# A change to a kernel

A Trainium2 kernel in Tile. Each change is traced through the code before it is run; then its result is given, and at the end why.

## The inputs

From the reference program:

~~~python
D_MODEL = 1024
BATCH = 1
SEQ = 1024
DEPTH = 2
N_MIXERS = 2
EXPAND = 2
D_INNER = EXPAND * D_MODEL
A_CHUNK = 128
A_GROUPS = 8
A_GROUP_DIM = D_INNER // A_GROUPS
B_HEADDIM = 64
B_HEADS = D_INNER // B_HEADDIM
B_GROUPS = 8
B_HEADS_PER_GROUP = B_HEADS // B_GROUPS
B_STATE = 128
B_CONV = 4
B_CHUNK = 128
B_GN = B_GROUPS * B_STATE
B_CONV_DIM = D_INNER + 2 * B_GN
B_IN_DIM = D_INNER + B_CONV_DIM + B_HEADS
N_A_LAYERS = (DEPTH + 1) // N_MIXERS
N_B_LAYERS = DEPTH // N_MIXERS
NORM_EPS = 1e-6
LN_EPS = 1e-5
kernel_name = "hybrid_sgu_ssd_interleaved"
_drawn_inputs = setup_inputs
def setup_inputs(seed: int = 0) -> dict:
    key = jax.random.key(seed)
    ks = jax.random.split(key, 20)
    f32 = jnp.float32
    nA, nB = N_A_LAYERS, N_B_LAYERS
    x = jax.random.normal(ks[0], (BATCH, SEQ, D_MODEL), f32)
    norm_w = 1.0 + 0.02 * jax.random.normal(ks[1], (DEPTH, D_MODEL), f32)
    final_norm_w = 1.0 + 0.02 * jax.random.normal(ks[2], (D_MODEL,), f32)
    a_w_in = jax.random.normal(ks[3], (nA, D_MODEL, 3 * D_INNER), f32) * D_MODEL ** -0.5
    a_ln_w = 1.0 + 0.02 * jax.random.normal(ks[4], (nA, D_INNER), f32)
    a_ln_b = 0.02 * jax.random.normal(ks[5], (nA, D_INNER), f32)
    a_w_s = jax.random.normal(ks[6], (nA, A_GROUPS, A_CHUNK, A_CHUNK), f32) * A_CHUNK ** -0.5
    a_b_s = 1.0 + 0.1 * jax.random.normal(ks[7], (nA, A_GROUPS, A_CHUNK), f32)
    a_w_out = jax.random.normal(ks[8], (nA, D_INNER, D_MODEL), f32) * D_INNER ** -0.5
    b_w_in = jax.random.normal(ks[9], (nB, D_MODEL, B_IN_DIM), f32) * D_MODEL ** -0.5
    b_conv_w = jax.random.normal(ks[10], (nB, B_CONV, B_CONV_DIM), f32) * B_CONV ** -0.5
    b_conv_b = 0.02 * jax.random.normal(ks[11], (nB, B_CONV_DIM), f32)
    dt0 = jnp.exp(jax.random.uniform(ks[12], (nB, B_HEADS), f32, np.log(1e-3), np.log(1e-1)))
    b_dt_bias = dt0 + jnp.log(-jnp.expm1(-dt0))
    b_a_log = jnp.log(jax.random.uniform(ks[13], (nB, B_HEADS), f32, 1.0, 16.0))
    b_d_skip = 1.0 + 0.1 * jax.random.normal(ks[14], (nB, B_HEADS), f32)
    b_norm_w = 1.0 + 0.02 * jax.random.normal(ks[15], (nB, D_INNER), f32)
    b_w_out = jax.random.normal(ks[16], (nB, D_INNER, D_MODEL), f32) * D_INNER ** -0.5
    return {"x": x, "norm_w": norm_w, "final_norm_w": final_norm_w,
            "a_w_in": a_w_in, "a_ln_w": a_ln_w, "a_ln_b": a_ln_b, "a_w_s": a_w_s, "a_b_s": a_b_s,
            "a_w_out": a_w_out,
            "b_w_in": b_w_in, "b_conv_w": b_conv_w, "b_conv_b": b_conv_b, "b_dt_bias": b_dt_bias,
            "b_a_log": b_a_log, "b_d_skip": b_d_skip, "b_norm_w": b_norm_w, "b_w_out": b_w_out}
def setup_inputs(seed=0):
    import zlib
    import numpy as np
    out = dict(_drawn_inputs(seed))
    spreads = {}
    factors = {'final_norm_w': 2.783,
     'a_ln_w': 7.191,
     'a_ln_b': 6.761,
     'b_conv_b': 3.19,
     'b_norm_w': 4.342}
    for name, (base, spread) in spreads.items():
        noise = np.random.default_rng([zlib.crc32(name.encode()), seed]).standard_normal(out[name].shape)
        drawn = base * np.exp(spread * noise) if base else spread * noise
        out[name] = __import__('jax').numpy.asarray(drawn.astype(out[name].dtype))
    for name, factor in factors.items():
        out[name] = (out[name] * factor).astype(out[name].dtype)
    return out
~~~

## The kernel

This version passes the check below. Parts that the changes do not touch are left out, as marked.

~~~python
from contextlib import ExitStack
import concourse.bass as bass
import concourse.tile as tile
from concourse import mybir
from concourse.masks import make_identity
from concourse._compat import with_exitstack
F32 = mybir.dt.float32
F32R = mybir.dt.float32r
AF = mybir.ActivationFunctionType
ALU = mybir.AluOpType
PSUM = bass.MemoryType.PSUM
DRAM = bass.MemoryType.DRAM
P = 128
T = 1024
D = 1024
DI = 2048
NT = T // P
KD = D // P
KI = DI // P
G = 8
NH = 32
NORM_EPS = 1e-6
LN_EPS = 1e-5
# ... lines 24 to 46 left out
):
# ... lines 48 to 50 left out
    a_w_in, a_w_out = a_w_in[0], a_w_out[0]
    b_w_in, b_w_out = b_w_in[0], b_w_out[0]
    cst = ctx.enter_context(tc.tile_pool(name="cst", bufs=1))
    sb = ctx.enter_context(tc.tile_pool(name="sb", bufs=1))
    ps = ctx.enter_context(tc.tile_pool(name="ps", bufs=1, space=PSUM))
    dr = ctx.enter_context(tc.tile_pool(name="dr", bufs=1, space=DRAM))
    def s8(shape, name, dt=F32):
        return sb.tile(shape, dt, name=name, tag="s8", bufs=16)
    def q4(shape, name):
        return sb.tile(shape, F32, name=name, tag="q4", bufs=6)
    def k2(shape, name, dt=F32):
        return sb.tile(shape, dt, name=name, tag="k2", bufs=3)
    def k1(shape, name):
        return sb.tile(shape, F32, name=name, tag="k1", bufs=3)
    def tiny(shape, name):
        return sb.tile(shape, F32, name=name, tag="tiny", bufs=8)
    def wr(shape, name="wr"):
        return sb.tile(shape, F32, name=name, tag="wr", bufs=4)
    def wh(shape):
        return sb.tile(shape, F32R, name="wh", tag="wh", bufs=3)
    def wl(shape):
        return sb.tile(shape, F32R, name="wl", tag="wl", bufs=3)
    def acc2(name):
        return ps.tile([P, 2, 512], F32, name=name, tag="acc2", bufs=ACC2)
    def sm(name):
        return ps.tile([P, 512], F32, name=name, tag="sm", bufs=8 - 2 * ACC2)
    def split(hi, lo, src):
        nc.scalar.copy(out=hi, in_=src)
        nc.vector.tensor_tensor(out=lo, in0=src, in1=hi.bitcast(F32), op=ALU.subtract)
    def load_w(srcs, kt, name):
        n = sum(s.shape[1] for s in srcs)
        raw = wr([P, kt, n])
        o = 0
        for s in srcs:
            w = s.shape[1]
            nc.sync.dma_start(out=raw[:, :, o:o + w], in_=s.rearrange("(k p) n -> p k n", p=P))
            o += w
        hi, lo = wh([P, kt, n]), wl([P, kt, n])
        split(hi, lo, raw)
        return hi, lo
    def mm3(o, l, r, start, stop):
        nc.tensor.matmul(out=o, lhsT=l[0], rhs=r[0], start=start, stop=False)
        nc.tensor.matmul(out=o, lhsT=l[0], rhs=r[1], start=False, stop=False)
        nc.tensor.matmul(out=o, lhsT=l[1], rhs=r[0], start=False, stop=stop)
    def rsqrt(dst, src, scale, eps, n, rows=P):
        v = tiny([P, 8], "rv")[:rows, :n]
        r = tiny([P, 8], "rr")[:rows, :n]
        u = tiny([P, 8], "ru")[:rows, :n]
        nc.vector.tensor_scalar(v, src, scale, eps, ALU.mult, ALU.add)
        nc.gpsimd.tensor_tensor(r, v, mhalf[:rows, :n], ALU.pow)
        nc.vector.tensor_tensor(u, r, r, ALU.mult)
        nc.vector.tensor_tensor(u, u, v, ALU.mult)
        nc.vector.tensor_scalar(u, u, -0.5, 1.5, ALU.mult, ALU.add)
        nc.vector.tensor_tensor(dst, r, u, ALU.mult)
    ident = cst.tile([P, P], F32, name="ident")
    make_identity(nc, ident)
    ones = cst.tile([P, P], F32, name="ones")
    nc.vector.memset(ones, 1.0)
    mask = cst.tile([P, P], F32, name="mask")
    nc.gpsimd.affine_select(out=mask, in_=ones, pattern=[[1, P]], compare_op=ALU.is_ge,
                            fill=0.0, base=0, channel_multiplier=-1)
    mhalf = cst.tile([P, 8], F32, name="mhalf")
    nc.vector.memset(mhalf, -0.5)
    def row_norm(row):
        sq = acc2("junk").rearrange("p a b -> p (a b)")
        ss = tiny([P, 8], "ss")
        nc.scalar.activation(sq, row, AF.Square, accum_out=ss[:, 0:1])
        rs = tiny([P, 8], "rs")
        rsqrt(rs[:, 0:1], ss[:, 0:1], 1.0 / D, NORM_EPS, 1)
        return rs
    def norm_rows_T(row, nwb, H, t):
        rs = row_norm(row)
        nc.vector.scalar_tensor_tensor(row, row, rs[:, 0:1], nwb, ALU.mult, ALU.mult)
        th, tt = t // 4, t % 4
        for kh in range(2):
            tp = sm("tp")
            for k in range(4):
                kk = kh * 4 + k
                nc.tensor.transpose(out=tp[:, k * P:(k + 1) * P], in_=row[:, kk * P:(kk + 1) * P],
                                    identity=ident)
            hi, lo = H[kh][th]
            split(hi[:, :, tt * P:(tt + 1) * P], lo[:, :, tt * P:(tt + 1) * P],
                  tp.rearrange("p (k t) -> p k t", k=4))
    nwb = [k2([P, 512], "nwb") for _ in range(2)]
    xr = x.rearrange("(c p) d -> c p d", p=P)
    HS = {n: (s8([P, 4, 512], "hh", F32R), s8([P, 4, 512], "hl", F32R))
          for n in ("A11", "A12", "A22", "S1", "S2", "S3", "S4")}
    class Block:
        def __init__(self, W, token_major, done, eng=nc.vector):
            self.W, self.token_major, self.done, self.eng = W, token_major, done, eng
            self.b, self.Y, self.acc = {}, {}, {}
        def load(self, kh, j):
            r = wr([P, 4, 256])
            nc.sync.dma_start(out=r, in_=self.W(kh, j).rearrange("(k p) n -> p k n", p=P))
            self.b[kh, j] = r
        def prep(self, n):
            b, TT = self.b, self.eng.tensor_tensor
            if n == 1:
                src = b[0, 0]
            elif n == 2:
                src = b[1, 0]
            elif n == 4:
                self.t1 = q4([P, 4, 256], "t1")
                self.t2 = q4([P, 4, 256], "t2")
                TT(out=self.t1, in0=b[0, 1], in1=b[0, 0], op=ALU.subtract)
                TT(out=self.t2, in0=b[1, 1], in1=self.t1, op=ALU.subtract)
                TT(out=b[1, 0], in0=self.t2, in1=b[1, 0], op=ALU.subtract)
                src = b[1, 0]
            elif n == 6:
                src = self.t2
            elif n == 7:
                TT(out=b[0, 1], in0=b[1, 1], in1=b[0, 1], op=ALU.subtract)
                src = b[0, 1]
            elif n == 5:
                src = self.t1
            else:
                src = b[1, 1]
            h_, l_ = wh([P, 4, 256]), wl([P, 4, 256])
            split(h_, l_, src)
            self.Y[n] = (h_, l_)
        def mm(self, n, i):
            Xh, Xl = HS[("A11", "A12", "S4", "A22", "S1", "S2", "S3")[n - 1]]
            Y = self.Y[n]
            if n not in self.acc:
                self.acc[n] = acc2("acc")
            acc = self.acc[n][:, i]
            if self.token_major:
                for j in range(2):
                    s = slice((2 * i + j) * P, (2 * i + j + 1) * P)
                    for k in range(4):
                        mm3(acc[:, j * 256:(j + 1) * 256], [Xh[:, k, s], Xl[:, k, s]], [y_[:, k, :] for y_ in Y],
                            k == 0, k == 3)
            else:
                m = slice(i * P, (i + 1) * P)
                for k in range(4):
                    mm3(acc, [y_[:, k, m] for y_ in Y], [Xh[:, k, :], Xl[:, k, :]], k == 0, k == 3)
            self.post(n, i, acc)
        def post(self, n, i, a):
            TT = nc.vector.tensor_tensor
# ... lines 190 to 205 left out
            elif n == 3:
                self.done("C12", i, a, self.u2[:, i])
        def run(self):
            for kh, j in ((0, 0), (1, 0), (0, 1), (1, 1)):
                self.load(kh, j)
            for n in (1, 2, 4, 6, 7, 5, 3):
                self.prep(n)
                for i in range(2):
                    self.mm(n, i)
    v_d = [dr.tile([P, NT, 256], F32, name=f"v_d{g}") for g in range(G)]
    stats = cst.tile([P, NT, G, 6], F32, name="stats")
    def v_block(gp, eng=nc.vector):
        def done(name, i, a, b):
            th, j = int(name[1]) - 1, int(name[2]) - 1
            g = 2 * gp + j
            vt = k2([P, 2, 256], "vt")
            vf = vt.rearrange("p a b -> p (a b)")
            if name == "C21":
                nc.vector.tensor_tensor(out=vf, in0=b, in1=a, op=ALU.subtract)
            else:
                nc.vector.tensor_tensor(out=vf, in0=a, in1=b, op=ALU.add)
            t0 = th * 4 + 2 * i
            for q in range(2):
                nc.vector.bn_stats(out=stats[:, t0 + q, g, :], in_=vt[:, q, :])
            nc.sync.dma_start(out=v_d[g][:, t0:t0 + 2, :], in_=vt)
        def W(kh, j):
            c = 2 * DI + (2 * gp + j) * 256
            return a_w_in[kh * 512:(kh + 1) * 512, c:c + 256]
        return Block(W, True, done, eng)
    blk0 = v_block(0, nc.gpsimd)
    F = {}
    def tokens(ts_, rows):
        ss = tiny([P, 8], "ss")
        n = len(ts_)
        for i in range(n):
            junk = acc2("junk").rearrange("p a b -> p (a b)")
            nc.scalar.activation(junk, rows[i], AF.Square, accum_out=ss[:, i:i + 1])
        rs = tiny([P, 8], "rs")
        rsqrt(rs[:, 0:n], ss[:, 0:n], 1.0 / D, NORM_EPS, n)
        for i, t in enumerate(ts_):
            th, tt = t // 4, t % 4
            sl = slice(tt * P, (tt + 1) * P)
            def put(name, src):
                hi, lo = HS[name]
                split(hi[:, :, sl], lo[:, :, sl], src)
            f = rows[i].rearrange("p (h k t) -> p h k t", h=2, k=4)
            F[t] = f
            tps = []
            for kh in range(2):
                xh = rows[i][:, kh * 512:(kh + 1) * 512]
                nc.vector.scalar_tensor_tensor(xh, xh, rs[:, i:i + 1], nwb[kh], ALU.mult, ALU.mult)
                tp = sm("tp")
                for k in range(4):
                    nc.tensor.transpose(out=tp[:, k * P:(k + 1) * P], in_=xh[:, k * P:(k + 1) * P], identity=ident)
                nc.scalar.copy(out=f[:, kh], in_=tp.rearrange("p (k t) -> p k t", k=4))
            for kh in range(2):
                if th == 0 or kh == 1:
                    put(f"A{th + 1}{kh + 1}", f[:, kh])
            if th == 1:
                f0 = F[tt]
                PT = nc.gpsimd.tensor_tensor
                PT(out=f[:, 1], in0=f[:, 0], in1=f[:, 1], op=ALU.add)
                PT(out=f[:, 0], in0=f0[:, 0], in1=f[:, 0], op=ALU.subtract)
                nc.vector.tensor_tensor(out=f0[:, 0], in0=f[:, 1], in1=f0[:, 0], op=ALU.subtract)
                put("S2", f0[:, 0])
                PT(out=f0[:, 1], in0=f0[:, 1], in1=f0[:, 0], op=ALU.subtract)
                put("S3", f[:, 0])
                put("S1", f[:, 1])
                put("S4", f0[:, 1])
    xps = []
    for pr in range(2):
        xp = s8([P, 2, D], "xp")
        xps.append(xp)
        for j in range(2):
            nc.sync.dma_start(out=xp[:, j, :], in_=xr[2 * pr + j])
        if pr == 0:
            for h in range(2):
# ... lines 283 to 308 left out
    tp = sm("tp")
    nc.tensor.transpose(out=tp[:, 0:P], in_=prow, identity=ident)
    nc.tensor.transpose(out=tp[:, P:P + 80], in_=prow2[:80, :], identity=ident[:80, :80])
    par = cst.tile([P, 208], F32, name="par")
    nc.scalar.copy(out=par, in_=tp[:, 0:208])
# ... lines 314 to 316 left out
    bnw = lambda c: par[:, 160 + c:161 + c]
    convb = lambda c: par[:, 176 + c:177 + c]
    for gp in range(G // 2):
        if gp:
            v_block(gp).run()
        if gp == 1:
# ... lines 323 to 328 left out
            wcT_d = dr.tile([P, G, P], F32, name="wcT_d")
            addb_d = dr.tile([P, G, 2, P], F32, name="addb_d")
# ... lines 331 to 346 left out
    mv = cst.tile([P, NT, 2], F32, name="mv")
    for t in range(NT):
        nc.vector.bn_aggr(out=mv[:, t, :], in_=stats[:, t])
    vr = cst.tile([P, NT], F32, name="vr")
    rsqrt(vr, mv[:, :, 1], 1.0, LN_EPS, NT)
    y_d = []
    for g in range(G):
        v = s8([P, NT, 256], "v")
        nc.sync.dma_start(out=v, in_=v_d[g])
        mw = sb.tile([P, 3, P], F32, name="mw", tag="mw", bufs=1)
# ... lines 357 to 362 left out
        def done_zu(name, i, a, b):
            th, j = int(name[1]) - 1, int(name[2]) - 1
            ym = y[:, i, th * 512:(th + 1) * 512]
            TT = nc.vector.tensor_tensor
            if j == 0:
                if name == "C11":
                    TT(out=ym, in0=a, in1=b, op=ALU.add)
                else:
                    TT(out=ym, in0=b, in1=a, op=ALU.subtract)
                nc.scalar.activation(ym, ym, AF.Silu)
            else:
                TT(out=b, in0=a, in1=b, op=ALU.add)
                TT(out=ym, in0=b, in1=ym, op=ALU.mult)
        Block(lambda kh, j: a_w_in[kh * 512:(kh + 1) * 512, j * DI + g * 256:j * DI + (g + 1) * 256],
              False, done_zu).run()
        for m in range(2):
            c = g * 2 + m
            for th in range(2):
                mx = sm("mx")
                for q in range(4):
                    nc.tensor.matmul(out=mx[:, q * P:(q + 1) * P], lhsT=v[:, th * 4 + q, m * P:(m + 1) * P],
                                     rhs=mw[:, 0, :], start=True, stop=True)
                tmp = k2([P, 4, P], "mxs")
                nc.vector.scalar_tensor_tensor(
                    tmp, mx.rearrange("p (a b) -> p a b", a=4), lnw(c),
                    mw[:, 1 + m, :].unsqueeze(1).broadcast_to([P, 4, P]), ALU.mult, ALU.add)
                yv = y[:, m, th * 512:(th + 1) * 512].rearrange("p (a b) -> p a b", a=4)
                nc.vector.tensor_tensor(out=yv, in0=tmp, in1=yv, op=ALU.mult)
        yd = dr.tile([P, 2, T], F32, name=f"y_d{g}")
        y_d.append(yd)
        nc.sync.dma_start(out=yd, in_=y)
    def load_act(src, th, scale):
        R = []
        for kq in range(4):
            raw = s8([P, 4, 512], "yraw")
            for j in range(2):
                nc.sync.dma_start(
                    out=raw[:, 2 * j:2 * j + 2, :],
                    in_=src[2 * kq + j][:, :, th * 512:(th + 1) * 512])
            if scale is not None:
                scale(raw, kq, th)
            hi = s8([P, 4, 512], "yh", F32R)
            lo = s8([P, 4, 512], "yl", F32R)
            split(hi, lo, raw)
            R.append((hi, lo))
        return R
    def out_gemm(R, w, nb, acc, kcs):
        for kc in kcs:
            W = load_w([w[kc * 256:(kc + 1) * 256, nb * 512:(nb + 1) * 512]], 2, "wo")
            for tt in range(4):
                for k in range(2):
                    kk = kc * 2 + k
                    l = [m[:, kk % 4, tt * P:(tt + 1) * P] for m in R[kk // 4]]
                    r = [m[:, k, :] for m in W]
                    mm3(acc[tt // 2][:, tt % 2, :], l, r, kk == 0, kk == KI - 1)
    def out_evac(acc, res, nb, rows):
        for tt in range(4):
            t = tt
            xs = k2([P, 512], "res")
            nc.sync.dma_start(out=xs, in_=res(tt)[:, nb * 512:(nb + 1) * 512])
            nc.vector.tensor_tensor(out=rows[tt][:, nb * 512:(nb + 1) * 512], in0=acc[tt // 2][:, tt % 2, :],
                                    in1=xs, op=ALU.add)
    h1_d = [dr.tile([P, D], F32, name=f"h1_d{t}") for t in range(NT)]
    nwb = q4([P, D], "nwb")
    nc.sync.dma_start(out=nwb, in_=norm_w[1, :].partition_broadcast(P))
    H2 = None
    for th in range(2):
        R = load_act(y_d, th, None)
        rp = [s8([P, 2, D], "h1") for _ in range(2)]
        rows = [rp[i // 2][:, i % 2, :] for i in range(4)]
        for nb in range(2):
            acc = [acc2("ao") for _ in range(2)]
            out_gemm(R, a_w_out, nb, acc, range(8))
            out_evac(acc, lambda tt: xr[th * 4 + tt], nb, rows)
        if th == 0:
            H2 = [[None, None], [None, None]]
        for kh in range(2):
            H2[kh][th] = (s8([P, 4, 512], "h2", F32R), s8([P, 4, 512], "h2", F32R))
        for tt in range(4):
            t = th * 4 + tt
            nc.sync.dma_start(out=h1_d[t], in_=rows[tt])
            norm_rows_T(rows[tt], nwb, H2, t)
    hv = cst.tile([P, 4], F32, name="hv")
    nc.sync.dma_start(out=hv[0:32, 0:1], in_=b_dt_bias[0].rearrange("(h o) -> h o", o=1))
    for q in range(4):
        nc.sync.dma_start(out=hv[q * 32:(q + 1) * 32, 1:2], in_=b_a_log[0].rearrange("(h o) -> h o", o=1))
    dsk = cst.tile([P, 16], F32, name="dsk")
    dskv = b_d_skip[0].rearrange("(c f) -> f c", f=2)
    for f in range(2):
        nc.sync.dma_start(out=dsk[f * 64:(f + 1) * 64, :], in_=dskv[f].partition_broadcast(64))
    nA = hv[:, 2:3]
    nc.scalar.activation(nA, hv[:, 1:2], AF.Exp)
    nc.vector.tensor_scalar(nA, nA, -1.0, None, ALU.mult)
    c0 = DI + DI + 2048
    raw = wr([P, 8, 32])
    nc.sync.dma_start(out=raw, in_=b_w_in[:, c0:c0 + 32].rearrange("(k p) n -> p k n", p=P))
    wdh, wdl = wh([P, 8, 32]), wl([P, 8, 32])
    split(wdh, wdl, raw)
    dtw = s8([P, 8, 256], "dtw")
    dtr = dtw[:, 0, :]
    for th in range(2):
        pd = sm("pd")
        for k in range(8):
            mm3(pd[0:32, :], [m[:, k, :] for m in (wdh, wdl)], [m[:, k % 4, :] for m in H2[k // 4][th]],
                k == 0, k == 7)
        for j in range(2):
            q = th * 2 + j
            nc.scalar.activation(dtr[q * 32:(q + 1) * 32, :], pd[0:32, j * 256:(j + 1) * 256], AF.Identity,
                                 bias=hv[0:32, 0:1])
    e_, s_, s2, p_ = (dtw[:, i, :] for i in range(1, 5))
    V = nc.vector
    V.scalar_tensor_tensor(e_, dtr, -1.0, dtr, ALU.mult, ALU.min)
    nc.scalar.activation(e_, e_, AF.Exp)
    V.tensor_scalar(s_, e_, 2.0, None, ALU.add)
    V.reciprocal(s_, s_)
    V.tensor_tensor(s_, s_, e_, ALU.mult)
    V.tensor_tensor(s2, s_, s_, ALU.mult)
    V.tensor_scalar(p_, s2, 1.0 / 17, None, ALU.mult)
    for k in range(7, 0, -1):
        V.scalar_tensor_tensor(p_, p_, 1.0 / (2 * k + 1), s2, ALU.add, ALU.mult)
    V.scalar_tensor_tensor(p_, p_, 1.0, s_, ALU.add, ALU.mult)
    V.tensor_scalar(s2, dtr, 0.0, None, ALU.max)
    dt = dtr
    V.scalar_tensor_tensor(dt, p_, 2.0, s2, ALU.mult, ALU.add)
    cs = dtw[:, 5, :]
    dA = dtw[:, 1, :]
    V.tensor_scalar(dA, dt, nA, None, ALU.mult)
    for j in range(2):
        V.tensor_tensor_scan(cs[:, j * P:(j + 1) * P], ones, dA[:, j * P:(j + 1) * P], 0.0, ALU.mult, ALU.add)
    ecs = dtw[:, 2, :]
    nc.scalar.activation(ecs, cs, AF.Exp)
    dte = dtw[:, 3, :]
    for j in range(2):
        V.tensor_scalar(dte[:, j * P:(j + 1) * P], cs[:, j * P:(j + 1) * P], cs[:, j * P + P - 1:j * P + P], -1.0,
                        ALU.subtract, ALU.mult)
    nc.scalar.activation(dte, dte, AF.Exp)
    cs_d = dr.tile([8, NH, P], F32, name="cs_d")
    ecs_d = dr.tile([8, NH, P], F32, name="ecs_d")
    dec_d = dr.tile([8, NH], F32, name="dec_d")
    for q in range(4):
        rs_ = slice(q * 32, (q + 1) * 32)
        for sc, src in ((cs_d, cs), (ecs_d, ecs)):
# ... lines 505 to 512 left out
    for i, src in enumerate((dt, dte, cs)):
        tp = sm("tp")
        for j in range(2):
            nc.tensor.transpose(out=tp[:, j * P:(j + 1) * P], in_=src[:, j * P:(j + 1) * P], identity=ident)
        nc.scalar.copy(out=tok[:, i], in_=tp[:, 0:256].rearrange("p (c r) -> p c r", c=2))
    nc.sync.dma_start(out=decb, in_=dec_d.rearrange("c h -> (c h)").partition_broadcast(P))
    def tokc(v, c, g):
        q, j = c // 2, c % 2
        return tok[:, v, j, q * 32 + 4 * g:q * 32 + 4 * g + 4]
    def proj_steps(g, st):
        X = s8([P, 2, T], "X")
        BC = s8([P, 2, T], "BC")
        Z = s8([P, 2, T], "Z")
        st.update(X=X, BC=BC, Z=Z)
        for kind, cols in (("z", (g * 256, g * 256 + 128)),
                           ("x", (DI + g * 256, DI + g * 256 + 128)),
                           ("bc", (2 * DI + g * P, 2 * DI + 1024 + g * P))):
            def srcs(kh):
                r = slice(kh * 512, (kh + 1) * 512)
                if kind == "bc":
                    return [b_w_in[r, c:c + P] for c in cols]
                return [b_w_in[r, cols[0]:cols[0] + 256]]
            W = [load_w(srcs(kh), 4, "wb") for kh in range(2)]
            acc = [acc2("ab") for _ in range(2)]
            for kh in range(2):
                for m in range(2):
                    for th in range(2):
                        for k in range(4):
                            l = [w[:, k, m * P:(m + 1) * P] for w in W[kh]]
                            r = [h_[:, k, :] for h_ in H2[kh][th]]
                            mm3(acc[m][:, th, :], l, r, kh == 0 and k == 0, kh == 1 and k == 3)
                        yield
            for m in range(2):
                a = acc[m].rearrange("p a b -> p (a b)")
                if kind == "z":
                    nc.scalar.copy(out=Z[:, m, :], in_=a)
                    continue
                dst = (X if kind == "x" else BC)[:, m, :]
                ch = (cols[m] - DI) // P
                nc.scalar.activation(dst, a, AF.Identity, scale=convw(3, ch), bias=convb(ch))
                for s in range(1, 4):
                    V.scalar_tensor_tensor(dst[:, s:], a[:, :T - s], convw(3 - s, ch), dst[:, s:],
                                           ALU.mult, ALU.add)
        for t_ in (X, BC, Z):
            nc.scalar.activation(t_, t_, AF.Silu)
    gd = []
    ss_d = dr.tile([G, T], F32, name="ss_d")
    rs_d = dr.tile([G, T], F32, name="rs_d")
    def ssd_steps(g, st):
        X, BC, Z = st["X"], st["BC"], st["Z"]
        E = s8([P, 2, 8, P], "E")
        for f in range(2):
            for pt in range(2):
                nc.sync.dma_start(out=E[f * 64:(f + 1) * 64, pt],
                                  in_=ecs_d[:, 4 * g + 2 * pt + f, :].partition_broadcast(64))
        work = {}
        state = [None]
        def stage_a(c):
            cl = slice(c * P, (c + 1) * P)
# ... lines 572 to 643 left out
        g_d = dr.tile([P, 2, T], F32, name=f"g_d{g}")
        gd.append(g_d)
        nc.sync.dma_start(out=g_d, in_=Z)
        sq = [q4([P, T], "gsq") for _ in range(2)]
        for m in range(2):
            nc.scalar.activation(sq[m], Z[:, m, :], AF.Square)
        V.tensor_tensor(out=sq[0], in0=sq[0], in1=sq[1], op=ALU.add)
        sr = q4([1, T], "srow")
        for th in range(2):
# ... lines 653 to 662 left out
        yield
    def interleave(a, na, b, nb):
        ia = 0
        for i in range(nb):
            next(b, None)
            while ia * nb < (i + 1) * na:
                next(a, None)
                ia += 1
        for _ in b:
            pass
        for _ in a:
            pass
    prev = None
    for g in range(G):
        st = {}
        pj = proj_steps(g, st)
        if prev is None:
            for _ in pj:
                pass
        else:
            interleave(ssd_steps(g - 1, prev), 18, pj, 24)
        prev = st
    fnwb = q4([P, D], "fnwb")
    for _ in ssd_steps(G - 1, prev):
        pass
    def gscale(raw, kq, th):
        for j in range(2):
            rb = k2([P, 512], "rb")
            nc.sync.dma_start(out=rb, in_=rs_d[2 * kq + j, th * 512:(th + 1) * 512].partition_broadcast(P))
            for m in range(2):
                V.scalar_tensor_tensor(raw[:, 2 * j + m, :], raw[:, 2 * j + m, :], bnw(4 * kq + 2 * j + m), rb,
                                       ALU.mult, ALU.mult)
    nc.sync.dma_start(out=fnwb, in_=final_norm_w.partition_broadcast(P))
    outr = out.rearrange("(c p) d -> c p d", p=P)
    for th in range(2):
        R = load_act(gd, th, gscale)
        rp = [s8([P, 2, D], "h2r") for _ in range(2)]
        rows = [rp[i // 2][:, i % 2, :] for i in range(4)]
        for nb in range(2):
            acc = [acc2("ao") for _ in range(2)]
            out_gemm(R, b_w_out, nb, acc, range(8))
            out_evac(acc, lambda tt: h1_d[th * 4 + tt], nb, rows)
        for tt in range(4):
            rs = row_norm(rows[tt])
            nc.vector.scalar_tensor_tensor(rows[tt], rows[tt], rs[:, 0:1], fnwb, ALU.mult, ALU.mult)
            nc.sync.dma_start(out=outr[th * 4 + tt], in_=rows[tt])
_INS = ['x', 'norm_w', 'final_norm_w', 'a_w_in', 'a_ln_w', 'a_ln_b', 'a_w_s', 'a_b_s', 'a_w_out', 'b_w_in',
        'b_conv_w', 'b_conv_b', 'b_dt_bias', 'b_a_log', 'b_d_skip', 'b_norm_w', 'b_w_out']
_OUTS = [((1, 1024, 1024), 'float32')]
def kernel(**inputs):
# ... lines 713 to 719 left out
    for name in _INS:
        a = _np.ascontiguousarray(inputs[name])
        arrays[f"in_{name}_dram"] = a
        args.append(nc.dram_tensor(f"in_{name}_dram", a.shape, _mybir.dt.from_np(a.dtype), kind="ExternalInput").ap())
    for i, (shape, dtype) in enumerate(_OUTS):
        dt = _mybir.dt.from_np(_np.dtype(dtype))
        args.append(nc.dram_tensor(f"out_{i}_dram", shape, dt, kind="ExternalOutput").ap())
# ... lines 727 to 732 left out
~~~

## The check

Each version is built for the chip and then run in the instruction-level simulator with its race detector on. The run must end, and the outputs must be finite and agree with the reference within bounds. A version can fail by a data race, a semaphore race, a deadlock, NaN or inf, wrong values, a read of memory that it has not written, or a refusal by the build. The simulator fills memory that was never written with NaN and refuses most reads of bytes that still belong to an earlier tile. Tile gives a tile its slot at its first write; tiles of one tag take their slots in the order in which the code first writes them, while other ready work may be reordered; a deadlock over slots is found when the kernel is built.

## Change 1, to the kernel above

~~~diff
--- before.py
+++ after.py
@@ -111,33 +111,41 @@
                             fill=0.0, base=0, channel_multiplier=-1)
     mhalf = cst.tile([P, 8], F32, name="mhalf")
     nc.vector.memset(mhalf, -0.5)
-    def row_norm(row):
-        sq = acc2("junk").rearrange("p a b -> p (a b)")
-        ss = tiny([P, 8], "ss")
-        nc.scalar.activation(sq, row, AF.Square, accum_out=ss[:, 0:1])
-        rs = tiny([P, 8], "rs")
-        rsqrt(rs[:, 0:1], ss[:, 0:1], 1.0 / D, NORM_EPS, 1)
-        return rs
-    def norm_rows_T(row, nwb, H, t):
-        rs = row_norm(row)
-        nc.vector.scalar_tensor_tensor(row, row, rs[:, 0:1], nwb, ALU.mult, ALU.mult)
+    def put_tokens(H, t, row, f0, full):
         th, tt = t // 4, t % 4
+        sl = slice(tt * P, (tt + 1) * P)
+        def put(name, src):
+            hi, lo = H[name]
+            split(hi[:, :, sl], lo[:, :, sl], src)
+        f = row.rearrange("p (h k t) -> p h k t", h=2, k=4)
         for kh in range(2):
             tp = sm("tp")
             for k in range(4):
-                kk = kh * 4 + k
-                nc.tensor.transpose(out=tp[:, k * P:(k + 1) * P], in_=row[:, kk * P:(kk + 1) * P],
-                                    identity=ident)
-            hi, lo = H[kh][th]
-            split(hi[:, :, tt * P:(tt + 1) * P], lo[:, :, tt * P:(tt + 1) * P],
-                  tp.rearrange("p (k t) -> p k t", k=4))
+                nc.tensor.transpose(out=tp[:, k * P:(k + 1) * P],
+                                    in_=row[:, (kh * 4 + k) * P:(kh * 4 + k + 1) * P], identity=ident)
+            nc.scalar.copy(out=f[:, kh], in_=tp.rearrange("p (k t) -> p k t", k=4))
+        for kh in range(2):
+            if th == 0 or kh == 1 or full:
+                put(f"A{th + 1}{kh + 1}", f[:, kh])
+        if th == 1:
+            a11, a12 = f0(0), f0(1)
+            PT = nc.gpsimd.tensor_tensor
+            PT(out=f[:, 1], in0=f[:, 0], in1=f[:, 1], op=ALU.add)
+            PT(out=f[:, 0], in0=a11, in1=f[:, 0], op=ALU.subtract)
+            nc.vector.tensor_tensor(out=a11, in0=f[:, 1], in1=a11, op=ALU.subtract)
+            put("S2", a11)
+            PT(out=a12, in0=a12, in1=a11, op=ALU.subtract)
+            put("S3", f[:, 0])
+            put("S1", f[:, 1])
+            put("S4", a12)
+    def new_H(names):
+        return {n: (s8([P, 4, 512], "hh", F32R), s8([P, 4, 512], "hl", F32R)) for n in names}
     nwb = [k2([P, 512], "nwb") for _ in range(2)]
     xr = x.rearrange("(c p) d -> c p d", p=P)
-    HS = {n: (s8([P, 4, 512], "hh", F32R), s8([P, 4, 512], "hl", F32R))
-          for n in ("A11", "A12", "A22", "S1", "S2", "S3", "S4")}
+    HS = new_H(("A11", "A12", "A22", "S1", "S2", "S3", "S4"))
     class Block:
-        def __init__(self, W, token_major, done, eng=nc.vector):
-            self.W, self.token_major, self.done, self.eng = W, token_major, done, eng
+        def __init__(self, H, W, token_major, done, eng=nc.vector):
+            self.H, self.W, self.token_major, self.done, self.eng = H, W, token_major, done, eng
             self.b, self.Y, self.acc = {}, {}, {}
         def load(self, kh, j):
             r = wr([P, 4, 256])
@@ -169,7 +177,7 @@
             split(h_, l_, src)
             self.Y[n] = (h_, l_)
         def mm(self, n, i):
-            Xh, Xl = HS[("A11", "A12", "S4", "A22", "S1", "S2", "S3")[n - 1]]
+            Xh, Xl = self.H[("A11", "A12", "S4", "A22", "S1", "S2", "S3")[n - 1]]
             Y = self.Y[n]
             if n not in self.acc:
                 self.acc[n] = acc2("acc")
@@ -231,7 +239,7 @@
         def W(kh, j):
             c = 2 * DI + (2 * gp + j) * 256
             return a_w_in[kh * 512:(kh + 1) * 512, c:c + 256]
-        return Block(W, True, done, eng)
+        return Block(HS, W, True, done, eng)
     blk0 = v_block(0, nc.gpsimd)
     F = {}
     def tokens(ts_, rows):
@@ -243,35 +251,11 @@
         rs = tiny([P, 8], "rs")
         rsqrt(rs[:, 0:n], ss[:, 0:n], 1.0 / D, NORM_EPS, n)
         for i, t in enumerate(ts_):
-            th, tt = t // 4, t % 4
-            sl = slice(tt * P, (tt + 1) * P)
-            def put(name, src):
-                hi, lo = HS[name]
-                split(hi[:, :, sl], lo[:, :, sl], src)
-            f = rows[i].rearrange("p (h k t) -> p h k t", h=2, k=4)
-            F[t] = f
-            tps = []
             for kh in range(2):
                 xh = rows[i][:, kh * 512:(kh + 1) * 512]
                 nc.vector.scalar_tensor_tensor(xh, xh, rs[:, i:i + 1], nwb[kh], ALU.mult, ALU.mult)
-                tp = sm("tp")
-                for k in range(4):
-                    nc.tensor.transpose(out=tp[:, k * P:(k + 1) * P], in_=xh[:, k * P:(k + 1) * P], identity=ident)
-                nc.scalar.copy(out=f[:, kh], in_=tp.rearrange("p (k t) -> p k t", k=4))
-            for kh in range(2):
-                if th == 0 or kh == 1:
-                    put(f"A{th + 1}{kh + 1}", f[:, kh])
-            if th == 1:
-                f0 = F[tt]
-                PT = nc.gpsimd.tensor_tensor
-                PT(out=f[:, 1], in0=f[:, 0], in1=f[:, 1], op=ALU.add)
-                PT(out=f[:, 0], in0=f0[:, 0], in1=f[:, 0], op=ALU.subtract)
-                nc.vector.tensor_tensor(out=f0[:, 0], in0=f[:, 1], in1=f0[:, 0], op=ALU.subtract)
-                put("S2", f0[:, 0])
-                PT(out=f0[:, 1], in0=f0[:, 1], in1=f0[:, 0], op=ALU.subtract)
-                put("S3", f[:, 0])
-                put("S1", f[:, 1])
-                put("S4", f0[:, 1])
+            F[t] = rows[i].rearrange("p (h k t) -> p h k t", h=2, k=4)
+            put_tokens(HS, t, rows[i], lambda kh: F[t - 4][:, kh], False)
     xps = []
     for pr in range(2):
         xp = s8([P, 2, D], "xp")
@@ -373,7 +357,7 @@
             else:
                 TT(out=b, in0=a, in1=b, op=ALU.add)
                 TT(out=ym, in0=b, in1=ym, op=ALU.mult)
-        Block(lambda kh, j: a_w_in[kh * 512:(kh + 1) * 512, j * DI + g * 256:j * DI + (g + 1) * 256],
+        Block(HS, lambda kh, j: a_w_in[kh * 512:(kh + 1) * 512, j * DI + g * 256:j * DI + (g + 1) * 256],
               False, done_zu).run()
         for m in range(2):
             c = g * 2 + m
@@ -391,57 +375,88 @@
         yd = dr.tile([P, 2, T], F32, name=f"y_d{g}")
         y_d.append(yd)
         nc.sync.dma_start(out=yd, in_=y)
-    def load_act(src, th, scale):
-        R = []
-        for kq in range(4):
-            raw = s8([P, 4, 512], "yraw")
-            for j in range(2):
-                nc.sync.dma_start(
-                    out=raw[:, 2 * j:2 * j + 2, :],
-                    in_=src[2 * kq + j][:, :, th * 512:(th + 1) * 512])
-            if scale is not None:
-                scale(raw, kq, th)
-            hi = s8([P, 4, 512], "yh", F32R)
-            lo = s8([P, 4, 512], "yl", F32R)
-            split(hi, lo, raw)
-            R.append((hi, lo))
-        return R
-    def out_gemm(R, w, nb, acc, kcs):
-        for kc in kcs:
-            W = load_w([w[kc * 256:(kc + 1) * 256, nb * 512:(nb + 1) * 512]], 2, "wo")
+    class Out:
+        def __init__(self, src, w, scale, res, stage):
+            self.src, self.w, self.scale, self.res, self.stage = src, w, scale, res, stage
+            self.R, self.rows, self.ss, self.acc = {}, {}, {}, {}
+        def prep(self, th, g):
+            j = g % 2
+            if j == 0:
+                self.raw = s8([P, 4, 512], "yraw")
+                self.R[th, g // 2] = (s8([P, 4, 512], "yh", F32R), s8([P, 4, 512], "yl", F32R))
+            raw = self.raw[:, 2 * j:2 * j + 2, :]
+            nc.sync.dma_start(out=raw, in_=self.src[g][:, :, th * 512:(th + 1) * 512])
+            if self.scale is not None:
+                self.scale(raw, g, th)
+            hi, lo = self.R[th, g // 2]
+            split(hi[:, 2 * j:2 * j + 2, :], lo[:, 2 * j:2 * j + 2, :], raw)
+        def step(self, th, nb, g):
+            if g == 0:
+                self.acc[th, nb] = [acc2("ao") for _ in range(2)]
+            acc = self.acc[th, nb]
+            W = load_w([self.w[g * 256:(g + 1) * 256, nb * 512:(nb + 1) * 512]], 2, "wo")
             for tt in range(4):
                 for k in range(2):
-                    kk = kc * 2 + k
-                    l = [m[:, kk % 4, tt * P:(tt + 1) * P] for m in R[kk // 4]]
-                    r = [m[:, k, :] for m in W]
-                    mm3(acc[tt // 2][:, tt % 2, :], l, r, kk == 0, kk == KI - 1)
-    def out_evac(acc, res, nb, rows):
-        for tt in range(4):
-            t = tt
-            xs = k2([P, 512], "res")
-            nc.sync.dma_start(out=xs, in_=res(tt)[:, nb * 512:(nb + 1) * 512])
-            nc.vector.tensor_tensor(out=rows[tt][:, nb * 512:(nb + 1) * 512], in0=acc[tt // 2][:, tt % 2, :],
-                                    in1=xs, op=ALU.add)
+                    kk = 2 * (g % 2) + k
+                    l = [m[:, kk, tt * P:(tt + 1) * P] for m in self.R[th, g // 2]]
+                    mm3(acc[tt // 2][:, tt % 2, :], l, [m[:, k, :] for m in W], g == 0 and k == 0,
+                        g == G - 1 and k == 1)
+        def evac(self, th, nb):
+            acc = self.acc.pop((th, nb))
+            for tt in range(4):
+                if nb == 0:
+                    self.rows[th, tt] = q4([P, D], "row")
+                    self.ss[th, tt] = tiny([P, 8], "ss")
+                cl = slice(nb * 512, (nb + 1) * 512)
+                r = self.rows[th, tt][:, cl]
+                xs = k2([P, 512], "res")
+                nc.sync.dma_start(out=xs, in_=self.res(th * 4 + tt)[:, cl])
+                nc.vector.tensor_tensor(out=r, in0=acc[tt // 2][:, tt % 2, :], in1=xs, op=ALU.add)
+                junk = sb.tile([P, 512], mybir.dt.bfloat16, name="junk", tag="k1", bufs=3)
+                nc.scalar.activation(junk, r, AF.Square, accum_out=self.ss[th, tt][:, nb:nb + 1])
+                if self.stage is not None:
+                    st = k2([P, 512], "stage")
+                    nc.scalar.copy(out=st, in_=r)
+                    nc.sync.dma_start(out=self.stage[th * 4 + tt][:, cl], in_=st)
+        def rstd(self, th, tt):
+            ss = self.ss.pop((th, tt))
+            nc.vector.tensor_tensor(out=ss[:, 2:3], in0=ss[:, 0:1], in1=ss[:, 1:2], op=ALU.add)
+            rsqrt(ss[:, 3:4], ss[:, 2:3], 1.0 / D, NORM_EPS, 1)
+            return ss[:, 3:4]
     h1_d = [dr.tile([P, D], F32, name=f"h1_d{t}") for t in range(NT)]
     nwb = q4([P, D], "nwb")
     nc.sync.dma_start(out=nwb, in_=norm_w[1, :].partition_broadcast(P))
-    H2 = None
-    for th in range(2):
-        R = load_act(y_d, th, None)
-        rp = [s8([P, 2, D], "h1") for _ in range(2)]
-        rows = [rp[i // 2][:, i % 2, :] for i in range(4)]
-        for nb in range(2):
-            acc = [acc2("ao") for _ in range(2)]
-            out_gemm(R, a_w_out, nb, acc, range(8))
-            out_evac(acc, lambda tt: xr[th * 4 + tt], nb, rows)
-        if th == 0:
-            H2 = [[None, None], [None, None]]
-        for kh in range(2):
-            H2[kh][th] = (s8([P, 4, 512], "h2", F32R), s8([P, 4, 512], "h2", F32R))
-        for tt in range(4):
-            t = th * 4 + tt
-            nc.sync.dma_start(out=h1_d[t], in_=rows[tt])
-            norm_rows_T(rows[tt], nwb, H2, t)
+    ao = Out(y_d, a_w_out, None, lambda t: xr[t], h1_d)
+    H2 = {}
+    def finish_a(th, tt):
+        row = ao.rows.pop((th, tt))
+        nc.vector.scalar_tensor_tensor(row, row, ao.rstd(th, tt), nwb, ALU.mult, ALU.mult)
+        if tt == 0:
+            H2.update(new_H(("A11", "A12") if th == 0 else ("A21", "A22", "S1", "S2", "S3", "S4")))
+        def f0(kh):
+            r = k2([P, 4, P], "f0")
+            hi, lo = (m[:, :, tt * P:(tt + 1) * P].bitcast(F32) for m in H2[f"A1{kh + 1}"])
+            nc.gpsimd.tensor_tensor(out=r, in0=hi, in1=lo, op=ALU.add)
+            return r
+        put_tokens(H2, th * 4 + tt, row, f0, True)
+    for g in range(G):
+        ao.prep(0, g)
+        ao.step(0, 0, g)
+    ao.evac(0, 0)
+    for g in range(G):
+        ao.step(0, 1, g)
+        if g % 2:
+            ao.prep(1, g - 1)
+            ao.prep(1, g)
+    ao.evac(0, 1)
+    for g in range(G):
+        ao.step(1, 0, g)
+        if g % 2 == 0:
+            finish_a(0, g // 2)
+    ao.evac(1, 0)
+    for g in range(G):
+        ao.step(1, 1, g)
+    ao.evac(1, 1)
     hv = cst.tile([P, 4], F32, name="hv")
     nc.sync.dma_start(out=hv[0:32, 0:1], in_=b_dt_bias[0].rearrange("(h o) -> h o", o=1))
     for q in range(4):
@@ -458,18 +473,49 @@
     nc.sync.dma_start(out=raw, in_=b_w_in[:, c0:c0 + 32].rearrange("(k p) n -> p k n", p=P))
     wdh, wdl = wh([P, 8, 32]), wl([P, 8, 32])
     split(wdh, wdl, raw)
-    dtw = s8([P, 8, 256], "dtw")
-    dtr = dtw[:, 0, :]
-    for th in range(2):
+    dtr = cst.tile([P, 256], F32, name="dtr")
+    z_d = [dr.tile([P, 2, T], F32, name=f"z_d{g}") for g in range(G)]
+    def z_block(b, eng=nc.vector):
+        def done(name, i, a, u):
+            th, j = int(name[1]) - 1, int(name[2]) - 1
+            zt = k2([P, 512], "zt")
+            if name == "C21":
+                nc.vector.tensor_tensor(out=zt, in0=u, in1=a, op=ALU.subtract)
+            else:
+                nc.vector.tensor_tensor(out=zt, in0=a, in1=u, op=ALU.add)
+            nc.scalar.activation(zt, zt, AF.Silu)
+            nc.sync.dma_start(out=z_d[2 * b + j][:, i, th * 512:(th + 1) * 512], in_=zt)
+        return Block(H2, lambda kh, j: b_w_in[kh * 512:(kh + 1) * 512, (2 * b + j) * 256:(2 * b + j + 1) * 256],
+                     False, done, eng)
+    def dt_mm(th):
         pd = sm("pd")
         for k in range(8):
-            mm3(pd[0:32, :], [m[:, k, :] for m in (wdh, wdl)], [m[:, k % 4, :] for m in H2[k // 4][th]],
-                k == 0, k == 7)
+            mm3(pd[0:32, :], [m[:, k, :] for m in (wdh, wdl)],
+                [m[:, k % 4, :] for m in H2[f"A{th + 1}{k // 4 + 1}"]], k == 0, k == 7)
         for j in range(2):
             q = th * 2 + j
             nc.scalar.activation(dtr[q * 32:(q + 1) * 32, :], pd[0:32, j * 256:(j + 1) * 256], AF.Identity,
                                  bias=hv[0:32, 0:1])
-    e_, s_, s2, p_ = (dtw[:, i, :] for i in range(1, 5))
+    zb = [z_block(b) for b in range(4)]
+    zb[0].eng = nc.gpsimd
+    dt_mm(0)
+    for kh, j in ((0, 0), (1, 0), (0, 1), (1, 1)):
+        zb[0].load(kh, j)
+    for n in (1, 2):
+        zb[0].prep(n)
+        for i in range(2):
+            zb[0].mm(n, i)
+        for i in range(2):
+            finish_a(1, 2 * (n - 1) + i)
+    for n in (4, 6, 7, 5, 3):
+        zb[0].prep(n)
+        for i in range(2):
+            zb[0].mm(n, i)
+    dt_mm(1)
+    for b in range(1, 4):
+        zb[b].run()
+    dtw = s8([P, 6, 256], "dtw")
+    e_, s_, s2, p_ = (dtw[:, i, :] for i in range(4))
     V = nc.vector
     V.scalar_tensor_tensor(e_, dtr, -1.0, dtr, ALU.mult, ALU.min)
     nc.scalar.activation(e_, e_, AF.Exp)
@@ -484,14 +530,14 @@
     V.tensor_scalar(s2, dtr, 0.0, None, ALU.max)
     dt = dtr
     V.scalar_tensor_tensor(dt, p_, 2.0, s2, ALU.mult, ALU.add)
-    cs = dtw[:, 5, :]
-    dA = dtw[:, 1, :]
+    cs = dtw[:, 4, :]
+    dA = dtw[:, 0, :]
     V.tensor_scalar(dA, dt, nA, None, ALU.mult)
     for j in range(2):
         V.tensor_tensor_scan(cs[:, j * P:(j + 1) * P], ones, dA[:, j * P:(j + 1) * P], 0.0, ALU.mult, ALU.add)
-    ecs = dtw[:, 2, :]
+    ecs = dtw[:, 1, :]
     nc.scalar.activation(ecs, cs, AF.Exp)
-    dte = dtw[:, 3, :]
+    dte = dtw[:, 2, :]
     for j in range(2):
         V.tensor_scalar(dte[:, j * P:(j + 1) * P], cs[:, j * P:(j + 1) * P], cs[:, j * P + P - 1:j * P + P], -1.0,
                         ALU.subtract, ALU.mult)
@@ -522,10 +568,8 @@
     def proj_steps(g, st):
         X = s8([P, 2, T], "X")
         BC = s8([P, 2, T], "BC")
-        Z = s8([P, 2, T], "Z")
-        st.update(X=X, BC=BC, Z=Z)
-        for kind, cols in (("z", (g * 256, g * 256 + 128)),
-                           ("x", (DI + g * 256, DI + g * 256 + 128)),
+        st.update(X=X, BC=BC)
+        for kind, cols in (("x", (DI + g * 256, DI + g * 256 + 128)),
                            ("bc", (2 * DI + g * P, 2 * DI + 1024 + g * P))):
             def srcs(kh):
                 r = slice(kh * 512, (kh + 1) * 512)
@@ -539,27 +583,26 @@
                     for th in range(2):
                         for k in range(4):
                             l = [w[:, k, m * P:(m + 1) * P] for w in W[kh]]
-                            r = [h_[:, k, :] for h_ in H2[kh][th]]
+                            r = [h_[:, k, :] for h_ in H2[f"A{th + 1}{kh + 1}"]]
                             mm3(acc[m][:, th, :], l, r, kh == 0 and k == 0, kh == 1 and k == 3)
                         yield
             for m in range(2):
                 a = acc[m].rearrange("p a b -> p (a b)")
-                if kind == "z":
-                    nc.scalar.copy(out=Z[:, m, :], in_=a)
-                    continue
                 dst = (X if kind == "x" else BC)[:, m, :]
                 ch = (cols[m] - DI) // P
                 nc.scalar.activation(dst, a, AF.Identity, scale=convw(3, ch), bias=convb(ch))
                 for s in range(1, 4):
                     V.scalar_tensor_tensor(dst[:, s:], a[:, :T - s], convw(3 - s, ch), dst[:, s:],
                                            ALU.mult, ALU.add)
-        for t_ in (X, BC, Z):
+        for t_ in (X, BC):
             nc.scalar.activation(t_, t_, AF.Silu)
     gd = []
     ss_d = dr.tile([G, T], F32, name="ss_d")
     rs_d = dr.tile([G, T], F32, name="rs_d")
     def ssd_steps(g, st):
-        X, BC, Z = st["X"], st["BC"], st["Z"]
+        X, BC = st["X"], st["BC"]
+        Z = s8([P, 2, T], "Z")
+        nc.sync.dma_start(out=Z, in_=z_d[g])
         E = s8([P, 2, 8, P], "E")
         for f in range(2):
             for pt in range(2):
@@ -680,32 +723,46 @@
             for _ in pj:
                 pass
         else:
-            interleave(ssd_steps(g - 1, prev), 18, pj, 24)
+            interleave(ssd_steps(g - 1, prev), 18, pj, 16)
         prev = st
+    def gscale(raw, g, th):
+        rb = k2([P, 512], "rb")
+        nc.sync.dma_start(out=rb, in_=rs_d[g, th * 512:(th + 1) * 512].partition_broadcast(P))
+        for m in range(2):
+            V.scalar_tensor_tensor(raw[:, m, :], raw[:, m, :], bnw(2 * g + m), rb, ALU.mult, ALU.mult)
+    outr = out.rearrange("(c p) d -> c p d", p=P)
+    bo = Out(gd, b_w_out, gscale, lambda t: h1_d[t], None)
+    def finish_b(th, tt):
+        row = bo.rows.pop((th, tt))
+        nc.vector.scalar_tensor_tensor(row, row, bo.rstd(th, tt), fnwb, ALU.mult, ALU.mult)
+        nc.sync.dma_start(out=outr[th * 4 + tt], in_=row)
+    def bo_first():
+        for g in range(G - 1):
+            bo.prep(0, g)
+            bo.step(0, 0, g)
+            yield
+    interleave(ssd_steps(G - 1, prev), 18, bo_first(), 7)
     fnwb = q4([P, D], "fnwb")
-    for _ in ssd_steps(G - 1, prev):
-        pass
-    def gscale(raw, kq, th):
-        for j in range(2):
-            rb = k2([P, 512], "rb")
-            nc.sync.dma_start(out=rb, in_=rs_d[2 * kq + j, th * 512:(th + 1) * 512].partition_broadcast(P))
-            for m in range(2):
-                V.scalar_tensor_tensor(raw[:, 2 * j + m, :], raw[:, 2 * j + m, :], bnw(4 * kq + 2 * j + m), rb,
-                                       ALU.mult, ALU.mult)
     nc.sync.dma_start(out=fnwb, in_=final_norm_w.partition_broadcast(P))
-    outr = out.rearrange("(c p) d -> c p d", p=P)
-    for th in range(2):
-        R = load_act(gd, th, gscale)
-        rp = [s8([P, 2, D], "h2r") for _ in range(2)]
-        rows = [rp[i // 2][:, i % 2, :] for i in range(4)]
-        for nb in range(2):
-            acc = [acc2("ao") for _ in range(2)]
-            out_gemm(R, b_w_out, nb, acc, range(8))
-            out_evac(acc, lambda tt: h1_d[th * 4 + tt], nb, rows)
-        for tt in range(4):
-            rs = row_norm(rows[tt])
-            nc.vector.scalar_tensor_tensor(rows[tt], rows[tt], rs[:, 0:1], fnwb, ALU.mult, ALU.mult)
-            nc.sync.dma_start(out=outr[th * 4 + tt], in_=rows[tt])
+    bo.prep(0, G - 1)
+    bo.step(0, 0, G - 1)
+    bo.evac(0, 0)
+    for g in range(G):
+        bo.step(0, 1, g)
+        if g % 2:
+            bo.prep(1, g - 1)
+            bo.prep(1, g)
+    bo.evac(0, 1)
+    for g in range(G):
+        bo.step(1, 0, g)
+        if g % 2 == 0:
+            finish_b(0, g // 2)
+    bo.evac(1, 0)
+    for g in range(G):
+        bo.step(1, 1, g)
+    bo.evac(1, 1)
+    for tt in range(4):
+        finish_b(1, tt)
 _INS = ['x', 'norm_w', 'final_norm_w', 'a_w_in', 'a_ln_w', 'a_ln_b', 'a_w_s', 'a_b_s', 'a_w_out', 'b_w_in',
         'b_conv_w', 'b_conv_b', 'b_dt_bias', 'b_a_log', 'b_d_skip', 'b_norm_w', 'b_w_out']
 _OUTS = [((1, 1024, 1024), 'float32')]
~~~

### Trace

Step 1. Hunks in order.
- `row_norm` and `norm_rows_T` go. `put_tokens` and `new_H` come in (tags sm, s8).
- `Block` takes `H`; both phase-A callers pass `HS`.
- `tokens` calls `put_tokens(HS, ..., False)`.
- `load_act`, `out_gemm`, `out_evac` become class `Out`: s8 for raw/hi/lo, q4 rows, tiny `ss`, k2 `res`/`stage`, k1 bf16 `junk`, acc2 `ao`.
- The first output projection is rewritten with `finish_a`; `H2` becomes a dict of eight names.
- `dtr` moves to cst, `dtw` shrinks to 6 rows, `z_d` and `z_block` are new.
- `proj_steps` drops z; `ssd_steps` loads Z from `z_d[g]`.
- The tail interleaves `bo_first` with the last `ssd_steps`.

Step 2. Are `HS` values unchanged? Per kh, `put_tokens` transposes columns of `row` and copies into `f[:, kh]`, the same 512 columns just read. For t=4, `F[t - 4]` is F[0], the old `F[tt]`. The lambda is called only when th is 1, inside the same trip. S1=A21+A22, S3=A11-A21, S2=S1-A11 and S4=A12-S2 keep their order. Values stand.

Step 3. For `H2`, `f0(kh)` rebuilds A11 (kh 0) or A12 (kh 1) as `hi + lo` from F32R tiles bitcast to F32, on GpSimd, all in SBUF. `split` made lo as src minus hi, so the sum returns src within lo's rounding. `put(f"A{th + 1}{kh + 1}")` precedes the overwrite of `f[:, 0]`, and `full` makes A21 exist for `dt_mm(1)` and `proj_steps`. Two k2 tiles are live per call out of 3.

Step 4. Slots of s8 (16). First projection: R for th 0 is 8 tiles plus a raw. In the nb=1 loop at g=1, `prep(1,0)` wants three more: 8+3=11. At g=7, R[0,3] has had its last reader in `step(0,1,7)`, earlier in the code, so R1 reaches 8. `finish_a(0,0)` adds 4: 12. `finish_a(1,0)` adds 12 while A11 and A12 hold 4: exactly 16. Must R1 be gone by then? Its last reader is `step(1,1,7)`, earlier in the code and needing no s8. Full, yet not circular. z blocks print no s8 tile, and `dtw` is first written after `zb[3].run()`, the last reader of the S tiles.

Step 5. Main loop: A tiles 8, X and BC twice 4, Z and E 2, total 14, where the old count was 15; any unseen holder has one more slot. Tail: X, BC, Z, E 4, R 8, raw 1, total 13, once the last projection has released H2.

Step 6. q4 (6): nwb plus four rows is 5. Rows for th 1 are first written in `evac(1,0)`, after `finish_a(0,3)` at g=6. Next, `zb[0].prep(4)` writes t1 and t2 after `finish_a(1,3)`. What if post(1) takes q4? It is left out; one tile makes 6, and were it more, `finish_a(1,*)` takes no q4 and still releases rows. Tail: fnwb plus 4 rows, with gsq and srow before them.

Step 7. tiny (8): four `ss` are held, and `rsqrt` takes v, r, u: 7. The result goes into `ss[:, 3:4]`, not a new tile. `ss` columns 0 and 1 are written by the two `evac` calls before `rstd` adds them.

Step 8. wh and wl (3 each): `wdh` and `wdl` are held through `zb[0]` until `dt_mm(1)`. Each `prep` takes one of each, used up by its `mm`, leaving two to alternate. wr: four loads follow the small `raw`, which the split frees.

Step 9. Does `zb[0]` read unwritten H2? n=1 and n=2 use A11 and A12, complete after `finish_a(0,3)`. n=4 is the first to need th 1 data and follows `finish_a(1,3)` (n=1 gives tt 0,1; n=2 gives 2,3). That closes it.

Step 10. `z_block` signs: `done_zu` uses b-a for C21 and a+b for the others; `zt` does the same. It writes `z_d[2 * b + j][:, i, th * 512...]`; i is the 128-channel half, matching the old `Z[:, m, :]`. Four names times two i cover two tiles completely, Silu applied once, since `for t_ in (X, BC)` drops Z. One input in PSUM and one in SBUF is legal on VectorE.

Step 11. dt: dA takes row 0 (e_ is dead), ecs row 1 (s_ is dead after p_), dte row 2 (s2 is dead after dt), cs row 4. Left-out lines after `cs_d` might index `dtw`; the printed ones do not.

Step 12. `Out.step`: g=0, k=0 starts; g=3, k=1 reads kk=3 of R[th,1] with weight rows 896 to 1023; g=7, k=1 stops. Each tt owns a 512-column fp32 bank, the accumulation unit in the Trainium skill's PSUM page. `gscale` with `bnw(2 * g + m)` equals the old 4kq+2j+m. The h1 residual is copied to `stage` before `finish_a` scales the row, so `h1_d` holds raw values.

Step 13. Space in bytes, k1 taken as 1024: s8 131072, q4 24576, k2 6144, k1 3072, tiny 256, wr 16384, wh and wl 24576, mw 1536: 207616. Printed cst before: ident, ones, mask 1536; mhalf 32; stats 1536; par 832; mv 64; vr 32; hv 32 (padded); dsk 64: 4128. With dtr's 1024 the sum is 212768. The Trainium skill's SBUF page gives about 208 KiB usable, 212992. It fits only narrowly, but left-out cst tiles or a smaller k1 could break it; this stays a real risk. The bf16 `junk` is 1024 bytes with an F32 `accum_out`, and ScalarE sums its fp32 results.

Step 14. Tail interleave: `bo.prep(0, g)` for g up to 6 reads `gd[g]`, appended in earlier `ssd_steps`. `rs_d[g]` is written in left-out lines, and no printed line after `ssd_steps` writes it; the row-per-group layout fits a write per g. `bo` holds two acc2 tiles through `ssd_steps(7)` until `evac(0,0)`, which needs `gd[7]`. If ssd takes acc2 beyond ACC2-2, that is a cycle; ACC2 and the stage bodies are left out. `rb` joins the k2 queue there as well, also not decidable. proj yields 2·2·2·2=16, matching the new constant.

Step 15. No printed line shows a fault. Riskiest new access: `finish_a(1,0)` writing twelve s8 tiles, closed by `step(1,1,7)` being R1's last reader, earlier in the code. Remaining doubts are the space margin and PSUM slots in the interleaved tail. The forecast is a pass.

Verdict before the run: it passes the check (chance of passing: 73 in 100).

### Result

The version passed the check.

## Why change 1 passed

A near version deadlocked:

~~~text
DeadlockException: Deadlock detected!
Tile hl_5951 (needed by I-5983, InstTensorTensor from kernel.py::79) is waiting for a slot of tag 's8' of pool 'sb' (bufs=16); all of that tag's slots are held by dtw_5853, hh_5211, hh_5213, hh_5940, hh_5942, hh_5944, hh_5946, hh_5948, hh_5950, hl_5212, hl_5214, hl_5941, hl_5943, hl_5945, hl_5947, hl_5949.
Tile f0_6093 (needed by I-6094, InstTensorTensor from kernel.py::439) is waiting for a slot of tag 'k2' of pool 'sb' (bufs=3); all of that tag's slots are held by f0_5970, f0_6013, f0_6091.
[cut]
~~~

From that version to this one:

~~~diff
--- before.py
+++ after.py
@@ -474,6 +474,5 @@
     wdh, wdl = wh([P, 8, 32]), wl([P, 8, 32])
     split(wdh, wdl, raw)
-    dtw = s8([P, 8, 256], "dtw")
-    dtr = dtw[:, 0, :]
+    dtr = cst.tile([P, 256], F32, name="dtr")
     z_d = [dr.tile([P, 2, T], F32, name=f"z_d{g}") for g in range(G)]
     def z_block(b, eng=nc.vector):
@@ -514,5 +513,8 @@
             zb[0].mm(n, i)
     dt_mm(1)
-    e_, s_, s2, p_ = (dtw[:, i, :] for i in range(1, 5))
+    for b in range(1, 4):
+        zb[b].run()
+    dtw = s8([P, 6, 256], "dtw")
+    e_, s_, s2, p_ = (dtw[:, i, :] for i in range(4))
     V = nc.vector
     V.scalar_tensor_tensor(e_, dtr, -1.0, dtr, ALU.mult, ALU.min)
@@ -529,12 +531,12 @@
     dt = dtr
     V.scalar_tensor_tensor(dt, p_, 2.0, s2, ALU.mult, ALU.add)
-    cs = dtw[:, 5, :]
-    dA = dtw[:, 1, :]
+    cs = dtw[:, 4, :]
+    dA = dtw[:, 0, :]
     V.tensor_scalar(dA, dt, nA, None, ALU.mult)
     for j in range(2):
         V.tensor_tensor_scan(cs[:, j * P:(j + 1) * P], ones, dA[:, j * P:(j + 1) * P], 0.0, ALU.mult, ALU.add)
-    ecs = dtw[:, 2, :]
+    ecs = dtw[:, 1, :]
     nc.scalar.activation(ecs, cs, AF.Exp)
-    dte = dtw[:, 3, :]
+    dte = dtw[:, 2, :]
     for j in range(2):
         V.tensor_scalar(dte[:, j * P:(j + 1) * P], cs[:, j * P:(j + 1) * P], cs[:, j * P + P - 1:j * P + P], -1.0,
@@ -564,6 +566,4 @@
         q, j = c // 2, c % 2
         return tok[:, v, j, q * 32 + 4 * g:q * 32 + 4 * g + 4]
-    for b in range(1, 4):
-        zb[b].run()
     def proj_steps(g, st):
         X = s8([P, 2, T], "X")
~~~

The tightest place is `finish_a(1, 0)`. The tiles of `A11` and `A12` hold 4 of the 16 `s8` slots, and `new_H(("A21", "A22", "S1", "S2", "S3", "S4"))` brings 12 more, which makes exactly 16. `R` of the first projection is free by then, because its last reader, `ao.step(1, 1, 7)`, stands earlier.

`dtr = cst.tile([P, 256], F32, name="dtr")` lets `dt_mm(0)` write before `finish_a(1, 0)` without an `s8` slot. `dtw` is first written after `zb[3].run()`, when the S tiles have had their last reader.

In the near version `dtr` was `dtw[:, 0, :]`, so `dt_mm(0)` gave `dtw` a slot. The demand became 17. The message lists `dtw_5853`, four tiles of A11 and A12, and eleven of the twelve new ones. The missing one, `hl_5951`, is the last created, the low part of `S4`. `dtw` is released only after its later readers, and in the message it still holds its slot while `hl_5951` waits: likely a cycle through those readers. The waiting `f0_6093` is likely a consequence, since earlier `f0` tiles wait for the S4 split. The rule, that a tile holds its slot from first write to last access, takes its first half from the stated check, and the message fits the second.

The trace in hindsight. The forecast was right. Step 4 decided it: it counted "exactly 16" and placed `dtw` after `zb[3].run()`, which is the point the near version broke. One clause is false: step 13 says that "a smaller k1 could break it". The bf16 `junk` alone makes a `k1` slot 1024 bytes, which the sum already counts, so on the side of `k1` only a larger tile could break the fit. Step 13's sum recounts to 212768, only narrowly below about 208 KiB, and the allocations of `tok` (3 by 2 by 128 fp32, 3072 bytes) and `decb` are left out. If `tok` had room of its own, the sum would pass about 208 KiB, so the print alone does not establish the margin. Steps 5, 6, 10 and 14 also lean on left-out lines of `post`, the stages and `ACC2`. The result settles that the build found room and no slot cycle over q4 or acc2, and that no bad read arose over q4, acc2 or `rs_d` in the simulator. It settles nothing about the chip.

To carry over. When a change makes a long-lived group fill a tag's slots exactly, count every tile of that tag first written earlier and read later, including a scratch tile that one small early write makes live. Here one such tile turned 16 into 17.
